# A change to a kernel

A Trainium2 kernel in Tile. Each change is traced through the code before it is run; then its result is given, and at the end why.

## The inputs

From the reference program:

~~~python
D_MODEL = 1024
BATCH = 1
SEQ = 256
DEPTH = 2
PLE_DIM = 256
N_MIXERS = 2
D_FF = 2816
FFN_HALF = 0.5
MLA_HEADS = 16
MLA_Q_RANK = 512
MLA_KV_RANK = 256
MLA_NOPE = 64
MLA_ROPE = 32
MLA_V = 64
ROPE_THETA = 10000.0
FOX_HEADS = 16
FOX_HEAD_DIM = 64
Q_BLOCK = 128
EPS = 1e-6
N_MLA_LAYERS = (DEPTH + N_MIXERS - 1) // N_MIXERS
N_FOX_LAYERS = DEPTH // N_MIXERS
DEPTH_2 = 1
CHUNK = 64
CONV_A_GROUPS = 8
CONV_A_GROUP_DIM = D_MODEL // 16
CONV_A_DIM = CONV_A_GROUPS * CONV_A_GROUP_DIM
CONV_A_WIDTH = 3
DN_HEADS = 4
DN_HEAD_DIM = D_MODEL // 8
DN_DIM = DN_HEADS * DN_HEAD_DIM
DN_CONV_WIDTH = 4
MIX_DIM = CONV_A_DIM + DN_DIM
IN_PROJ_DIM = 3 * CONV_A_DIM + 4 * DN_DIM + 2 * DN_HEADS
N_GROUPS = 4
EXPERTS_PER_GROUP = 8
N_EXPERTS = N_GROUPS * EXPERTS_PER_GROUP
TOP_K = 2
EXPERT_FF = D_MODEL // 2
MOE_BLOCK = 128
_drawn_inputs = setup_inputs
def setup_inputs(seed=0):
    out = dict(first_inputs(seed))
    for name, value in second_inputs(seed + 1).items():
        if name != "x":
            out[name + "_2"] = value
    return out
def setup_inputs(seed=0):
    import zlib
    import numpy as np
    out = dict(_drawn_inputs(seed))
    spreads = {}
    factors = {'dn_norm_g_2': 3.085, 'conv_a_norm_g_2': 2.703, 'ffn_norm_g_2': 2.696}
    for name, (base, spread) in spreads.items():
        noise = np.random.default_rng([zlib.crc32(name.encode()), seed]).standard_normal(out[name].shape)
        drawn = base * np.exp(spread * noise) if base else spread * noise
        out[name] = __import__('jax').numpy.asarray(drawn.astype(out[name].dtype))
    for name, factor in factors.items():
        out[name] = (out[name] * factor).astype(out[name].dtype)
    return out
~~~

## The kernel

This version passes the check below. Parts that the changes do not touch are left out, as marked.

~~~python
from contextlib import ExitStack
import numpy as np
import concourse.bass as bass
import concourse.tile as tile
from concourse import mybir
F32 = mybir.dt.float32
F32R = mybir.dt.float32r
BF16 = mybir.dt.bfloat16
I32 = mybir.dt.int32
AF = mybir.ActivationFunctionType
ALU = mybir.AluOpType
AX = mybir.AxisListType
PSUM = bass.MemoryType.PSUM
P = 128
T = 256
KD = 8
NFF = 22
EPS = 1e-6
CAP = 64
NWS = 4
MORE = (9, 3)
NEG = -1.0e30
_GV = [
# ... lines 24 to 28 left out
_RV = [("qrope", 32), ("krope", 32), ("bf", 16), ("dt", 4), ("alog", 4), ("invf", 16)]
_CV = [("ident", 128), ("ones", 128), ("triu", 128), ("tris", 128), ("cmask", 128),
       ("iota", CAP), ("rev", 8), ("rev4", 4)]
_C2 = [("ninf", 128), ("pinf", 128), ("lv0", 128), ("lvt", 6 * 128), ("sel", 2)]
_SW = [("kpe", 32), ("fox", 16), ("ba", 8), ("rt", 36)]
def _offs(cols):
    d, o = {}, 0
    for n, w in cols:
        d[n] = (o, w)
        o += w
    return d, o
GV, NGV = _offs(_GV)
RV, NRV = _offs(_RV)
CV, NCV = _offs(_CV)
C2, NC2 = _offs(_C2)
SW, NSW = _offs(_SW)
SHAPE = {"in": (8, 256), "out": (2, 1024), "proj": (2, 1024), "gate": (8, 256), "z": (8, 256), "uq": (4, 384),
# ... lines 46 to 74 left out
    def __init__(self, parts, nk, cols):
        self.parts, self.half, self.cols = parts, nk // 2, cols
    def _get(self, k, which):
        j = k % self.half
        return self.parts[k // self.half][which][:, j * self.cols:(j + 1) * self.cols]
    def hi(self, k):
        return self._get(k, 0)
    def lo(self, k):
        return self._get(k, 1)
class Pairs:
    def __init__(self, hi, lo):
        self.h, self.l = hi, lo
    def hi(self, k):
        return self.h[k // 2][:, k % 2]
    def lo(self, k):
        return self.l[k // 2][:, k % 2]
def bc_mid(a, n):
    return a.rearrange("p (o x) -> p o x", o=1).broadcast_to([a.shape[0], n, a.shape[1]])
def bc_last(a, n):
    return a.rearrange("p (x o) -> p x o", o=1).broadcast_to([a.shape[0], a.shape[1], n])
class Builder:
    def __init__(self, ctx, tc, ins, outs, stop=None):
        self.ctx, self.tc, self.nc = ctx, tc, tc.nc
        self.ins, self.outs, self.stop = ins, outs, stop
        ep = ctx.enter_context
        self.cp = ep(tc.tile_pool(name="cp", bufs=1))
        self.pp = ep(tc.tile_pool(name="pp", bufs=1, space=PSUM))
        self.rings = []
        self.ring(6)
        self.plan = stream_plan()
        self.pos = 0
        self.n = 0
    def ring(self, n):
        pool = self.ctx.enter_context(self.tc.tile_pool(name=f"wr{len(self.rings)}", bufs=n, side="right"))
        self.rings.append((pool, n))
        self.order = [p for p, n in self.rings for _ in range(n)]
        self.at = -1
    def raw(self):
        self.at += 1
        return self.order[self.at % len(self.order)].tile([P, 2048], F32, tag="raw", name=self.nm("raw"))
    def open_dense(self):
        self.dense = ExitStack()
        ep, tc = self.dense.enter_context, self.tc
        self.xp = ep(tc.tile_pool(name="xp", bufs=1))
        self.ws = ep(tc.tile_pool(name="ws", bufs=NWS))
        self.sp = ep(tc.tile_pool(name="sp", bufs=2))
    def nm(self, s):
        self.n += 1
        return f"{s}{self.n}"
    def ps(self):
        return self.pp.tile([P, 512], F32, tag="b", name=self.nm("pb"), bufs=2)
    def psf(self):
        return self.pp.tile([P, 512], F32, tag="f", name=self.nm("pf"), bufs=2)
    def ps2(self):
        return self.pp.tile([P, 2, 512], F32, tag="a", name=self.nm("pa"), bufs=2)
    def load_consts(self):
        nc, cp = self.nc, self.cp
        self.gv = cp.tile([P, NGV], F32, name="gv")
        self.h = [cp.tile([P, 2, T], F32, name=f"h{i}") for i in range(4)]
        self.cv = cp.tile([P, NCV], F32, name="cv")
        self.rv = cp.tile([P, NRV], F32, name="rv")
        self.pos_i = cp.tile([P, 2], I32, name="pos_i")
# ... lines 137 to 144 left out
    def more_consts(self):
        nc, cp = self.nc, self.cp
        self.identb = cp.tile([P, P], BF16, name="identb")
        self.maskb = cp.tile([P, P], BF16, name="maskb")
        nc.vector.tensor_copy(self.identb, self.ident)
        nc.vector.tensor_copy(self.maskb, self.c("cmask"))
        raw = self.raw()
        nc.scalar.dma_start(raw[:, :KD * NSW], self.ins["smallw"])
        self.swhi, self.swlo = {}, {}
        for n, (o, wd) in SW.items():
            v = raw[:, KD * o:KD * (o + wd)].rearrange("p (k c) -> p k c", k=KD)
            if n == "rt":
                self.rw = cp.tile([P, KD, wd], F32, name="rw")
                o, w_ = GV["ffn2nd"]
                nc.vector.tensor_mul(self.rw, v, bc_last(self.gv[:, o:o + w_], wd))
            else:
                self.swhi[n] = self.xp.tile([P, KD, wd], F32R, name=f"swh_{n}")
                self.swlo[n] = self.xp.tile([P, KD, wd], F32R, name=f"swl_{n}")
                self.split(self.swhi[n], self.swlo[n], v)
    def c(self, n):
        o, w = CV[n]
        return self.cv[:, o:o + w]
    def g(self, n, i=0):
        o, w = GV[n]
        return self.gv[:, o + i:o + i + 1]
    def r(self, n):
        o, w = RV[n]
        return self.rv[:, o:o + w]
    def w(self, *key):
# ... lines 174 to 179 left out
        raw = self.raw()
        nc.sync.dma_start(raw[:, :n], self.ins["wall"][i][:, :n])
        parts = []
        for s in range(2):
            hi = self.ws.tile([P, 1024], F32R, tag="whi", name=self.nm("whi"))
            lo = self.ws.tile([P, 1024], F32R, tag="wlo", name=self.nm("wlo"))
# ... lines 186 to 191 left out
    def on_pool(self, key, s):
        f, _, kind, i = key
        if kind in ("uq", "ukv"):
            return i > 0
        if kind == "qkv":
            return i > 2
        return kind == "wo" and s == 1 or f == "blk2" and kind not in ("dq", "wo") and s == 1
    def split(self, hi, lo, src, gain=None):
        nc = self.nc
        if gain is None:
            nc.scalar.copy(hi, src)
            nc.vector.tensor_tensor(lo, src, hi.bitcast(F32), ALU.subtract)
        else:
            nc.scalar.activation(hi, src, AF.Copy, scale=gain)
            nc.vector.scalar_tensor_tensor(lo, src, gain, hi.bitcast(F32), ALU.mult, ALU.subtract)
    def tri(self, out, a, b, first, last, skip=False):
        nc = self.nc
        kw = dict(skip_group_check=skip)
        nc.tensor.matmul(out, a[0], b[0], start=first, stop=False, **kw)
        nc.tensor.matmul(out, a[0], b[1], start=False, stop=False, **kw)
        nc.tensor.matmul(out, a[1], b[0], start=False, stop=last, **kw)
    def rsqrt(self, pool, src, inv, tag, mult=None):
        nc = self.nc
        n = src.shape[1]
        t = [pool.tile([P, n], F32, tag=f"{tag}{i}", name=self.nm(tag)) for i in range(3)]
        m, r, u = t
        nc.vector.tensor_scalar(m, src, inv, EPS, ALU.mult, ALU.add)
        nc.vector.tensor_single_scalar(u.bitcast(I32), m.bitcast(I32), 1, ALU.logical_shift_right)
        nc.vector.tensor_scalar(r.bitcast(I32), u.bitcast(I32), -1, 0x5F3759DF, ALU.mult, ALU.add)
        for _ in range(3):
            nc.vector.tensor_mul(u, r, r)
            nc.vector.scalar_tensor_tensor(u, u, -0.5, m, ALU.mult, ALU.mult)
            nc.vector.scalar_tensor_tensor(r, u, 1.5, r, ALU.add, ALU.mult)
        if mult is not None:
            nc.vector.tensor_scalar(r, r, mult, None, ALU.mult)
        return r
    def tok_bc(self, out, col):
        self.nc.tensor.matmul(out, col.broadcast_to([P, P]), self.ident, start=True, stop=True)
    def xtiles(self):
        hi = [self.xp.tile([P, 2, T], F32R, tag=f"xh{i}", name=self.nm("xh")) for i in range(4)]
        lo = [self.xp.tile([P, 2, T], F32R, tag=f"xl{i}", name=self.nm("xl")) for i in range(4)]
        return Pairs(hi, lo)
    def prep(self, gname, bc=True):
        nc = self.nc
        X = self.xtiles()
        for k in range(KD):
            self.split(X.hi(k), X.lo(k), self.h[k // 2][:, k % 2], self.g(gname, k))
        acc = self.sp.tile([P, 512], F32, tag="sqa", name=self.nm("sqa"), bufs=1)
        for i in range(4):
# ... lines 241 to 244 left out
            sq = self.sp.tile([P, 512], F32, tag="sq", name=self.nm("sq"))
# ... lines 246 to 248 left out
        rT = self.tok_rstd([acc], 1.0 / 1024)
# ... lines 250 to 254 left out
        rB = self.sp.tile([P, T], F32, tag="rB", name=self.nm("rB"))
        nc.scalar.copy(rB, pb[:, :T])
        return X, rB, rT
    def tok_rstd(self, ss, inv):
        nc = self.nc
        pt = self.ps()
        for i, a in enumerate(ss):
            for t in range(2):
                nc.tensor.matmul(pt[:, 2 * i + t:2 * i + t + 1], a[:, t * P:(t + 1) * P], self.ones[:, :1],
                                 start=True, stop=True)
        return self.rsqrt(self.sp, pt[:, :2 * len(ss)], inv, "rT")
    def proj(self, jobs, nk, outer=False):
        if outer:
            for k in range(nk):
                for out, a, b, opens in jobs:
                    self.tri(out, a(k), b(k), k == 0 and opens, k == nk - 1, skip=True)
        else:
            for out, a, b, _ in jobs:
                for k in range(nk):
                    self.tri(out, a(k), b(k), k == 0, k == nk - 1)
    def ws_jobs(self, out, w, X, k0=0, cols=(0, 1), opens=True):
        jobs = []
        for n, s in enumerate(cols):
            c = slice(s * P, (s + 1) * P)
            jobs.append((out[:, n * T:(n + 1) * T], lambda k, c=c: (w.hi(k)[:, c], w.lo(k)[:, c]),
                         lambda k: (X.hi(k0 + k), X.lo(k0 + k)), opens and n == 0))
        return jobs
    def xs_job(self, out, w, X, t, c=None, k0=0, wk0=0, opens=True):
        ts = slice(t * P, (t + 1) * P)
        c = slice(None) if c is None else c
        return (out, lambda k: (X.hi(k0 + k)[:, ts], X.lo(k0 + k)[:, ts]),
                lambda k: (w.hi(wk0 + k)[:, c], w.lo(wk0 + k)[:, c]), opens)
    def small(self, n, X):
        wd = SW[n][1]
        pt = self.ps()
        hi, lo = self.swhi[n], self.swlo[n]
        for t in range(2):
            ts = slice(t * P, (t + 1) * P)
            for k in range(KD):
                self.tri(pt[:, t * wd:(t + 1) * wd], (X.hi(k)[:, ts], X.lo(k)[:, ts]), (hi[:, k], lo[:, k]),
                         k == 0, k == KD - 1)
        return pt[:, :2 * wd].rearrange("p (t c) -> p t c", t=2)
    def add_h(self, i, ps, scale=1.0):
        h = self.h[i].rearrange("p k t -> p (k t)")
        if scale == 1.0:
            self.nc.vector.tensor_add(h, ps, h)
        else:
            self.nc.vector.scalar_tensor_tensor(h, ps, scale, h, ALU.mult, ALU.add)
    def ffn(self, f, l):
        with self.tc.tile_pool(name="fp", bufs=2) as fp:
            self.ffn_(fp, f, l)
    def ffn_(self, fp, f, l):
        nc = self.nc
        X, rB, _ = self.prep(f"{f}_{l}")
# ... lines 309 to 311 left out
        def out_pair(j):
            w = self.w(f, l, "out", j)
            ahi, alo = acts.pop(j)
            last = j == half - 1
            order = [(d, s) for d in range(KD) for s in range(2)] if last else [(d, s) for s in range(2) for d in range(KD)]
            for d, s in order:
                c = slice(d * P, (d + 1) * P)
                ts = slice(s * T, (s + 1) * T)
                self.tri(acc[d // 2][:, (d % 2) * T:(d % 2 + 1) * T], (w.hi(s)[:, c], w.lo(s)[:, c]),
                         (ahi[:, ts], alo[:, ts]), j == 0 and s == 0 and d % 2 == 0, last and s == 1, skip=True)
                if last and s == 1 and d % 2 == 1:
                    self.add_h(d // 2, acc[d // 2], 0.5)
        for j in range(half):
# ... lines 325 to 331 left out
            tt = fp.tile([P, 4, T], F32, tag="tt", name=self.nm("tt"))
# ... lines 333 to 335 left out
            ahi = fp.tile([P, 512], F32R, tag="ahi", name=self.nm("ahi"), bufs=4)
            alo = fp.tile([P, 512], F32R, tag="alo", name=self.nm("alo"), bufs=4)
# ... lines 338 to 343 left out
    def ple_load(self, pool, l):
        raw = self.raw()
        self.nc.scalar.dma_start(raw[:, :512], self.ins["pT"][l])
        hi = pool.tile([P, 2, T], F32R, tag="phi", name=self.nm("phi"))
        lo = pool.tile([P, 2, T], F32R, tag="plo", name=self.nm("plo"))
        self.split(hi.rearrange("p k t -> p (k t)"), lo.rearrange("p k t -> p (k t)"), raw[:, :512])
        self.XP = Pairs([hi], [lo])
    def ple(self, l):
        with self.tc.tile_pool(name="fp", bufs=2) as fp:
            self.ple_(fp, l)
    def ple_(self, fp, l):
        nc = self.nc
        w = self.w("ple", l, "proj", 0)
        pps = fp.tile([P, 4, 512], F32, tag="pps", name=self.nm("pps"), bufs=1)
# ... lines 358 to 362 left out
        X, rB, _ = self.prep(f"ple_{l}")
        for i in range(4):
            o = self.psf()
            self.proj(self.ws_jobs(o, self.w("ple", l, "gate", i), X), KD, outer=i == 0)
            a = fp.tile([P, 512], F32, tag="pa", name=self.nm("pa"))
# ... lines 368 to 371 left out
    def attn_qk(self, pool, q, aug=None, scale=None):
        nc = self.nc
        kw = dict(skip_group_check=True)
        S = self.ps2()
# ... lines 376 to 388 left out
        mx = pool.tile([P, 2, 2], F32, tag="mx", name=self.nm("mx"))
        nb = pool.tile([P, 2, 2], F32, tag="nb", name=self.nm("nb"))
        rs = pool.tile([P, 2, 2], F32, tag="rs", name=self.nm("rs"))
# ... lines 392 to 398 left out
        p = pool.tile([P, 2, 3 * P], F32, tag="pr", name=self.nm("pr"))
# ... lines 400 to 408 left out
    def attn_pv(self, pool, p, v, o):
        nc = self.nc
        pT = pool.tile([P, 2, 3 * P], F32, tag="pT", name=self.nm("pT"))
# ... lines 412 to 439 left out
    def wo(self, key, X, hf, dh):
        w = self.w(key, 0, "wo", 2 * hf + dh)
        for i in range(2):
            o = self.psf()
            self.proj(self.ws_jobs(o, w, X, k0=4 * hf, cols=(2 * i, 2 * i + 1)), 4)
            self.add_h(2 * dh + i, o)
    def rope(self, pool, x, nh):
        nc = self.nc
        t = [pool.tile([P, 2, nh, 16], F32, tag=f"ro{nh}_{i}", name=self.nm("ro")) for i in range(4)]
        cb, sb = [a.rearrange("p t (o f) -> p t o f", o=1).broadcast_to([P, 2, nh, 16]) for a in (self.cos, self.sin)]
        x1, x2 = x[:, :, :, 0:16], x[:, :, :, 16:32]
        nc.vector.tensor_mul(t[0], x1, cb)
        nc.vector.tensor_mul(t[1], x2, sb)
        nc.vector.tensor_mul(t[2], x1, sb)
        nc.vector.tensor_mul(t[3], x2, cb)
        nc.vector.tensor_sub(x1, t[0], t[1])
        nc.vector.tensor_add(x2, t[2], t[3])
    def angles(self):
        nc, cp = self.nc, self.cp
        posf = cp.tile([P, 2], F32, name="posf")
        nc.vector.tensor_copy(posf, self.pos_i)
        ang = cp.tile([P, 2, 16], F32, name="ang")
# ... lines 462 to 471 left out
        for nme, shift in (("sin", 0.0), ("cos", 0.25)):
            k = cp.tile([P, 2, 16], F32, name=f"k_{nme}")
            y = cp.tile([P, 2, 16], F32, name=f"y_{nme}")
# ... lines 475 to 487 left out
    def mla(self):
        nc, tc = self.nc, self.tc
        with tc.tile_pool(name="mla", bufs=2) as mp, tc.tile_pool(name="mla1", bufs=1) as m1:
# ... lines 491 to 496 left out
            C = Pairs([m1.tile([P, 2, T], F32R, name=f"czh{i}") for i in range(3)],
                      [m1.tile([P, 2, T], F32R, name=f"czl{i}") for i in range(3)])
            sq = mp.tile([P, 6, T], F32, tag="big", name=self.nm("sqz"), bufs=1)
# ... lines 500 to 505 left out
            rl = m1.tile([P, 4], F32, name="rl")
            kpe = m1.tile([P, 2, 1, 32], F32, name="kpe")
            sp1 = m1.tile([P, 2], F32, name="sp1")
            def latent_norms():
# ... lines 510 to 518 left out
                r2 = m1.tile([P, 2], F32, name="r2")
                ms = m1.tile([P, 4], F32, name="ms")
# ... lines 521 to 525 left out
            def shared_key():
                for t in range(2):
                    nc.scalar.activation(kpe[:, t, 0], pk[:, t], AF.Copy, scale=rT[:, t:t + 1])
                    s3 = mp.tile([P, 32], F32, tag="s3", name=self.nm("s3"))
                    nc.scalar.activation(s3, kpe[:, t, 0], AF.Square, accum_out=sp1[:, t:t + 1])
                nc.vector.tensor_mul(kpe[:, :, 0], kpe[:, :, 0], bc_mid(self.r("krope"), 2))
                self.rope(m1, kpe, 1)
            O = self.xtiles()
            G = {}
            wkv = {}
            def proj_q(g):
# ... lines 537 to 539 left out
                q = mp.tile([P, 2, 4, 96], F32, tag="q", name=self.nm("q"), bufs=3)
# ... lines 541 to 548 left out
            def proj_kv(g):
                k_ = mp.tile([P, 2, 4, 96], F32, tag="k", name=self.nm("k"), bufs=3)
                v = mp.tile([P, 2, 256], F32, tag="v", name=self.nm("v"), bufs=3)
                for t in range(2):
                    o = self.psf()
                    self.proj([self.xs_job(o, wkv[g // 2], C, t, k0=4, wk0=2 * (g % 2))], 2)
                    nc.scalar.activation(k_[:, t, :, 0:64], o[:, 0:256].rearrange("p (h d) -> p h d", h=4), AF.Copy,
                                         scale=rl[:, 2 + t:3 + t])
                    nc.scalar.activation(v[:, t], o[:, 256:512], AF.Copy, scale=rl[:, 2 + t:3 + t])
                G[g] += [k_, v]
            def norms(g):
                q, k_, _ = G[g]
                sq = mp.tile([P, 6, T], F32, tag="big", name=self.nm("sqh"), bufs=1).rearrange("p a b -> p (a b)")
                sq1 = sq[:, 0:768].rearrange("p (t h d) -> p t h d", t=2, h=4)
                sq2 = sq[:, 768:1280].rearrange("p (t h d) -> p t h d", t=2, h=4)
                ss = mp.tile([P, 2, 2, 4], F32, tag="ss", name=self.nm("ss"))
# ... lines 565 to 571 left out
                rq = mp.tile([P, 2, 4], F32, tag="rq", name=self.nm("rq"), bufs=3)
# ... lines 573 to 580 left out
            def trans(g):
                tr = []
                for src, gn in ((G[g][0], "mlaq"), (G[g][1], "mlak")):
                    d = mp.tile([96, 4, T], F32, tag=gn + "T", name=self.nm(gn))
# ... lines 585 to 597 left out
            def qk(p):
                g, jj = p // 2, p % 2
                tr = G[g][4]
                return self.attn_qk(mp, [(tr[0][:, 2 * jj + j], tr[1][:, 2 * jj + j]) for j in range(2)],
                                    scale=G[g][3][:, :, 2 * jj:2 * jj + 2])
            def pv(p, pr):
                v, jj = G[p // 2][2], p % 2
                self.attn_pv(mp, pr, lambda j, t: v[:, t, (2 * jj + j) * 64:(2 * jj + j + 1) * 64], (O.hi(p), O.lo(p)))
            def fill(p, place):
                g = p // 2
                if place == 0:
                    if g + 2 < 4:
                        (proj_q, proj_kv)[p % 2](g + 2)
                    if p % 2 == 1 and g + 1 < 4:
                        trans(g + 1)
                elif p % 2 == 1 and g + 2 < 4:
                    norms(g + 2)
# ... lines 615 to 623 left out
    def fox(self):
        nc, tc = self.nc, self.tc
        with tc.tile_pool(name="fox", bufs=2) as mp, tc.tile_pool(name="fox1", bufs=1) as m1, \
                tc.tile_pool(name="foxd", bufs=1, space=bass.MemoryType.DRAM) as dp:
            X, _, rT = self.prep("mix_1", bc=False)
            cd = dp.tile([4, 16, T], F32, name="cd")
            aug = m1.tile([P, 2, 4, T], F32R, name="aug")
            nc.gpsimd.memset(aug.bitcast(F32), 1.0)
            def decay():
                pf = self.small("fox", X)
                f = m1.tile([P, 2, 16], F32, name="ff")
                fa = m1.tile([P, 2, 16], F32, name="ffa")
# ... lines 636 to 645 left out
                rows = [m1.tile([16, T], F32R, name=n) for n in ("chi", "clo", "nhi", "nlo")]
# ... lines 647 to 655 left out
            O = Pairs([m1.tile([P, 2, T], F32R, name=f"foh{i}") for i in range(4)],
                      [m1.tile([P, 2, T], F32R, name=f"fol{i}") for i in range(4)])
            G = {}
            def group(g):
                G[g] = {"qk": mp.tile([P, 2, 2, 4, 64], F32, tag="qk", name=self.nm("qk"), bufs=3),
                        "v": mp.tile([P, 2, 256], F32, tag="v", name=self.nm("v"), bufs=3)}
            def job(g, n):
                o = self.ps2()[:, 0] if g + n == 0 else self.psf()
                w = self.w("fox", 0, "qkv", 3 * g + n)
                return o, [self.xs_job(o[:, t * T:(t + 1) * T], w, X, t, opens=t == 0) for t in range(2)]
            def evac(g, n, o):
                for t in range(2):
                    dst = G[g]["v"][:, t] if n == 2 else G[g]["qk"][:, n, t].rearrange("p h d -> p (h d)")
                    nc.scalar.activation(dst, o[:, t * T:(t + 1) * T], AF.Copy, scale=rT[:, t:t + 1])
            def project(g, n, outer=False):
                if g not in G:
                    group(g)
                o, j = job(g, n)
                self.proj(j, KD, outer)
                evac(g, n, o)
            def norms(g):
                sq = mp.tile([P, 16, 64], F32, tag="big", name=self.nm("sqh"))
                q16 = G[g]["qk"].rearrange("p a t h d -> p (a t h) d")
                ss = mp.tile([P, 16], F32, tag="ss", name=self.nm("ss"))
                nc.scalar.activation(sq, q16, AF.Square)
                nc.vector.tensor_reduce(ss, sq, AX.X, ALU.add)
                rr = self.rsqrt(mp, ss, 1.0 / 64, "hr")
                nc.vector.tensor_scalar(rr[:, 0:8], rr[:, 0:8], 64.0 ** -0.5, None, ALU.mult)
                nc.vector.tensor_mul(q16, q16, bc_last(rr, 64))
            def trans(g):
                tr = []
                for n, gn in ((0, "foxq"), (1, "foxk")):
                    d = mp.tile([P, 2, T], F32, tag=gn + "T", name=self.nm(gn))
# ... lines 689 to 700 left out
            def qk(p):
                g, jj = p // 2, p % 2
                tr = G[g]["tr"]
                rows = slice(32 * g, 32 * g + 4)
                return self.attn_qk(mp, [(tr[0][j * 64:(j + 1) * 64, jj], tr[1][j * 64:(j + 1) * 64, jj]) for j in range(2)],
                                    aug=lambda j: (aug[rows, 0, 2 * jj + j], aug[rows, 1, 2 * jj + j]))
            def pv(p, pr):
                v, jj = G[p // 2]["v"], p % 2
                self.attn_pv(mp, pr, lambda j, t: v[:, t, (2 * jj + j) * 64:(2 * jj + j + 1) * 64], (O.hi(p), O.lo(p)))
# ... lines 710 to 733 left out
    def blk2(self):
        nc, tc = self.nc, self.tc
        Y = None
        with tc.tile_pool(name="b2", bufs=2) as mp, tc.tile_pool(name="b21", bufs=1) as m1:
            c2 = m1.tile([P, NC2], F32, name="c2")
# ... lines 739 to 741 left out
            PAD = 3
            def h4(a):
                return a.rearrange("p (h k) -> p h k", h=4)
            def m512(n):
                return m1.tile([P, 512], F32, tag=n, name=n)
            def sm(n, w_=8):
                return m1.tile([P, w_], F32, name=n)
            def project(n, evac, outer=False):
                for i in range(2):
                    o = self.psf()
                    self.proj(self.ws_jobs(o, self.w("blk2", 0, n, i), X), KD, outer=outer and i == 0)
                    evac(i, o.rearrange("p (s t) -> p s t", s=2))
            def scaled(n, dst, outer=False):
                project(n, lambda i, o: nc.vector.tensor_mul(dst[:, 2 * i:2 * i + 2], o, bc_mid(rB, 2)), outer)
            def t4(a):
                return a.rearrange("p i (s t) -> p (i s) t", s=2)
            def padded(n, outer=False):
                cb = mp.tile([P, 4, PAD + T], F32, tag="cb", name=self.nm("cb"))
                nc.vector.memset(cb[:, :, 0:PAD], 0.0)
                scaled(n, cb[:, :, PAD:], outer)
                return cb
            def conv(y, cb, gname, k, first, stride):
                off = PAD + 1 - k
                for f in range(4):
                    nc.scalar.activation(y[:, f], cb[:, f, off:off + T], AF.Copy, scale=self.g(gname, first + f))
                    for j in range(1, k):
                        nc.vector.scalar_tensor_tensor(y[:, f], cb[:, f, off + j:off + j + T],
                                                       self.g(gname, stride * j + first + f), y[:, f], ALU.mult, ALU.add)
            def norm_cols(y, sel, ncol, inv, mult=None):
                pt = self.ps()
                for f in range(4):
                    for t in range(2):
                        c = (f * 2 + t) * ncol
                        nc.tensor.matmul(pt[:, c:c + ncol], y[:, f, t * P:(t + 1) * P], sel, start=True, stop=True)
                return self.rsqrt(mp, pt[:, :8 * ncol], inv, f"nc{ncol}", mult)
            def norm_bc(r):
                pb = self.ps2()
                pf = pb.rearrange("p i t -> p (i t)")
                for c in range(8):
                    self.tok_bc(pf[:, c * P:(c + 1) * P], r[:, c:c + 1])
                return t4(pb)
            def sq4():
                return m1.tile([P, 4, T], F32, tag="sq4", name=self.nm("sq4"))
            def front(ti, n, outer=False):
                cb = padded(n, outer)
                y = m1.tile([P, 4, T], F32, tag=n, name=n)
                conv(y, cb, "dnconv", 4, 4 * ti, 12)
                nc.scalar.activation(y, y, AF.Silu)
                if n == "dv":
                    return y, None
                sq = sq4()
                nc.scalar.activation(sq, y, AF.Square)
                return y, sq
            def normed(y, sq, mult):
                r = norm_cols(sq, self.ones[:, :1], 1, 1.0, mult)
                nc.vector.tensor_mul(y, y, norm_bc(r))
# ... lines 798 to 800 left out
            for t in range(2):
                ts = slice(4 * t, 4 * t + 4)
                nc.vector.tensor_scalar(beta[:, ts], pb[:, t, 0:4], rT[:, t:t + 1], None, ALU.mult)
                nc.vector.scalar_tensor_tensor(al[:, ts], pb[:, t, 4:8], rT[:, t:t + 1], self.r("dt"), ALU.mult, ALU.add)
            normed(qT, sqq, 128.0 ** -0.5)
            kT, sqk = front(1, "dk")
            nc.vector.scalar_tensor_tensor(ab, al, -1.0, al, ALU.mult, ALU.max)
            nc.scalar.activation(ab, ab, AF.Exp, scale=-1.0)
            nc.scalar.activation(beta, beta, AF.Exp, scale=-1.0)
            nc.scalar.activation(ea, self.r("alog"), AF.Exp)
            nc.scalar.activation(ab, ab, AF.Ln, bias=1.0)
            nc.vector.tensor_scalar(beta, beta, 1.0, None, ALU.add)
            nc.vector.reciprocal(beta, beta)
            nc.vector.scalar_tensor_tensor(al, al, 0.0, ab, ALU.max, ALU.add)
            nc.vector.scalar_tensor_tensor(al.rearrange("p (t h) -> p t h", t=2), al.rearrange("p (t h) -> p t h", t=2),
                                           -1.0, bc_mid(ea, 2), ALU.mult, ALU.mult)
            pg = self.ps()
            nc.tensor.matmul(pg[:, :8], self.c("triu"), al, start=True, stop=True)
            gc, eg, kd = sm("gc"), sm("eg", 4), sm("kd", 4)
            nc.vector.tensor_copy(gc, pg[:, :8])
            normed(kT, sqk, None)
            dec, decT = [m512("dec0"), m512("dec1")], [m512("decT0"), m512("decT1")]
            egb = m512("egb")
            for t in range(2):
                G = self.ps()
# ... lines 826 to 838 left out
            for t in range(2):
                nc.scalar.activation(decT[t], decT[t], AF.Exp)
                nc.scalar.activation(dec[t], dec[t], AF.Exp, scale=-1.0)
            inT, XX = decT, [m1.tile([P, 2, 512], F32, name=f"XX{t}") for t in range(2)]
            L = dec
# ... lines 844 to 858 left out
            for t in range(2):
                l0 = mp.tile([P, 512], F32, tag="P2", name=self.nm("l0"))
# ... lines 861 to 866 left out
            for l in range(1, 7):
                for t in range(2):
# ... lines 869 to 872 left out
                    P2 = mp.tile([P, 512], F32, tag="P2", name=self.nm("P2"))
# ... lines 874 to 885 left out
            XT = [XX[t][:, 1] for t in range(2)]
# ... lines 887 to 898 left out
            nc.vector.tensor_mul(h4(qd), qT[:, :, P:T], h4(egb))
            be = sm("be", 4)
            nc.vector.tensor_mul(be, beta[:, 4:8], eg)
            def per_head(f):
                o = self.ps()
                for h in range(4):
                    hs = slice(h * P, (h + 1) * P)
                    a, b = f(h, hs)
                    nc.tensor.matmul(o[:, hs], a, b, start=True, stop=True)
                return o
            vn0, S1 = [m1.tile([P, 512], F32, tag=f"dec{i}", name=n) for i, n in enumerate(("vn0", "S1"))]
            r1 = m1.tile([P, 512], F32, tag="egb", name="r1")
            vn1 = m1.tile([P, 512], F32, tag="kdec", name="vn1")
# ... lines 912 to 917 left out
            ah = m1.tile([P, 4, T], F32, name="ah")
# ... lines 919 to 921 left out
            ya = m1.tile([P, 4, T], F32, name="ya")
# ... lines 923 to 925 left out
            sz = m1.tile([P, 4, T], F32, tag="dq", name="sz")
            scaled("dz", sz)
            nc.scalar.activation(sz, sz, AF.Silu)
            sq = sq4()
            nc.scalar.activation(sq, ya, AF.Square)
            r = norm_cols(sq, cc["sel"], 2, 1.0 / 64)
            ex = m1.tile([P, 16, 64], F32, tag="sq4", name="ex")
# ... lines 933 to 939 left out
            Y = self.xtiles()
            for k in range(4):
                self.split(Y.hi(k), Y.lo(k), ya[:, k], self.g("convag", k))
            yb = m1.tile([P, 4, T], F32, tag="dv", name="yb")
            sq = sq4()
            for i in range(2):
# ... lines 946 to 954 left out
                pv = po.rearrange("p (s t) -> p s t", s=2)
                nc.scalar.activation(sq[:, 2 * i:2 * i + 2], pv, AF.Square)
                nc.vector.tensor_mul(yb[:, 2 * i:2 * i + 2], pv, sz[:, 2 * i:2 * i + 2])
            r = norm_cols(sq, self.ones[:, :1], 1, 1.0 / 128)
# ... lines 959 to 964 left out
    def moe(self):
        nc, tc = self.nc, self.tc
        with tc.tile_pool(name="moe", bufs=2) as mp, tc.tile_pool(name="moe1", bufs=1) as m1:
            def sm(shape, n):
                return m1.tile(shape, F32, name=n)
            gb = self.raw()
            nc.scalar.dma_start(gb[:, :1024], self.ins["gb"][:, 0:1024])
            self.ring(MORE[1])
            pl = self.ps2()[:, 0, 0:72].rearrange("p (t c) -> p t c", t=2)
# ... lines 974 to 978 left out
            for hf in range(2):
                for t in range(2):
# ... lines 981 to 984 left out
                    pts.append((t, hf, pt))
            ht = {}
            hg = m1.tile([P, 2, 1024], F32, name="hg")
            ssh = sm([P, 2, 2], "ssh")
            for t, hf, pt in pts:
                d = ht[t, hf] = self.h[2 * t + hf].rearrange("p k t -> p (k t)")
                nc.scalar.copy(d, pt)
            lg = sm([P, 2, 36], "lg")
            nc.vector.tensor_copy(lg, pl)
            def bl(a, n):
                return a.rearrange("p (t o) -> p t o", o=1).broadcast_to(list(a.shape) + [n])
# ... lines 996 to 998 left out
            def first_max(src, n, rev, pre):
                m, oh, mi = sm([P, 2], pre + "m"), sm([P, 2, n], pre + "oh"), sm([P, 2], pre + "mi")
                nc.vector.tensor_reduce(m, src, AX.X, ALU.max)
                nc.vector.tensor_tensor(oh, src, bl(m, n), ALU.is_equal)
                nc.vector.tensor_mul(oh, oh, rev)
                nc.vector.tensor_reduce(mi, oh, AX.X, ALU.max)
                nc.vector.tensor_tensor(oh, rev, bl(mi, n), ALU.is_equal)
                return m, oh
            gm, goh = first_max(gl, 4, rev4, "g")
            gob = goh.rearrange("p t (g o) -> p t g o", o=1).broadcast_to([P, 2, 4, 8])
            sel, el = sm([P, 2, 4, 8], "sel"), sm([P, 2, 8], "el")
            nc.vector.tensor_mul(sel, el4, gob)
            nc.vector.tensor_reduce(el, sel.rearrange("p t g e -> p t e g"), AX.X, ALU.add)
            m1_, oh1 = first_max(el, 8, rev8, "e1")
            e2 = sm([P, 2, 8], "e2")
            nc.vector.scalar_tensor_tensor(e2, oh1, NEG, el, ALU.mult, ALU.add)
            m2_, oh2 = first_max(e2, 8, rev8, "e2")
            me, M = sm([P, 2, 8], "me"), sm([P, 2, 4, 8], "M")
            nc.vector.tensor_add(me, oh1, oh2)
            def eb(a):
                return a.rearrange("p t (o e) -> p t o e", o=1).broadcast_to([P, 2, 4, 8])
# ... lines 1020 to 1024 left out
            nc.tensor.matmul(pr[:, 32:64], self.c("tris"), Mf[:, 1], start=False, stop=True)
            rk = sm([P, 2, 32], "rk")
            nc.vector.scalar_tensor_tensor(rk, pr[:, :64].rearrange("p (t e) -> p t e", t=2), 1.0, Mf, ALU.add, ALU.mult)
            nc.vector.tensor_scalar(rk, rk, -1.0, None, ALU.add)
            for t, hf, _ in pts:
                nc.vector.tensor_mul(hg[:, t, hf * 512:(hf + 1) * 512], ht[t, hf], gb[:, hf * 512:(hf + 1) * 512])
            for t, hf, _ in pts:
                sq = mp.tile([P, 512], F32, tag="ea", name=self.nm("msq"))
                nc.scalar.activation(sq, ht[t, hf], AF.Square, accum_out=ssh[:, t, hf:hf + 1])
            ms = sm([P, 2], "ms")
            nc.vector.tensor_add(ms, ssh[:, :, 0], ssh[:, :, 1])
            rT = self.rsqrt(m1, ms, 1.0 / 1024, "mrT")
            ge, gp = sm([P, 2, 4], "ge"), sm([P, 2], "gp")
            nc.vector.tensor_sub(ge, gl, bl(gm, 4))
            x2, g1, g2 = sm([P, 2], "x2"), sm([P, 2], "g1"), sm([P, 2], "g2")
            nc.vector.tensor_sub(x2, m2_, m1_)
            nc.vector.tensor_mul(x2, x2, rT)
            nc.scalar.activation(x2, x2, AF.Exp)
            for t in range(2):
                nc.scalar.activation(ge[:, t], ge[:, t], AF.Exp, scale=rT[:, t:t + 1], accum_out=gp[:, t:t + 1])
            nc.vector.scalar_tensor_tensor(g1, x2, 1.0, gp, ALU.add, ALU.mult)
            nc.vector.reciprocal(g1, g1)
            nc.vector.tensor_mul(g2, g1, x2)
            ga, GA = sm([P, 2, 8], "ga"), sm([P, 2, 4, 8], "GA")
            nc.vector.tensor_mul(oh1, oh1, bl(g1, 8))
            nc.vector.tensor_mul(oh2, oh2, bl(g2, 8))
            nc.vector.tensor_add(ga, oh1, oh2)
            nc.vector.tensor_mul(GA, gob, eb(ga))
            GAf = GA.rearrange("p t g e -> p t (g e)")
            mx, m0, mi = sm([P, 1], "ovm"), sm([1, 1], "ovs"), m1.tile([1, 1], I32, name="ovi")
            nc.vector.tensor_reduce(mx, rk.rearrange("p t e -> p (t e)"), AX.X, ALU.max)
            pt = self.ps()
            nc.tensor.transpose(pt[:1, :P], mx, self.ident)
            nc.vector.tensor_reduce(m0, pt[:1, :P], AX.X, ALU.max)
            nc.vector.tensor_copy(mi, m0)
            top = nc.values_load(mi[0:1, 0:1], min_val=-1, max_val=T)
            iota = self.c("iota")
            loads, cur = [(e, kk) for pr_ in range(16) for kk in range(6) for e in (2 * pr_, 2 * pr_ + 1)], {}
            ahead = len(self.order) - 4
            def load(i):
                while len(cur) < min(len(loads), i + ahead):
                    e, kk = loads[len(cur)]
                    raw = self.raw()
                    nc.sync.dma_start(raw, self.ins["eall"][e * 6 + kk])
                    cur[len(cur)] = raw
                return cur[i]
            def gather(p):
                oh = mp.tile([P, 2, 2 * CAP], F32, tag="oh", name=self.nm("oh"))
                og = mp.tile([P, 2, 2 * CAP], F32, tag="og", name=self.nm("og"))
                for t in range(2):
                    for e in range(2):
                        c, sl = slice(2 * p + e, 2 * p + e + 1), slice(e * CAP, (e + 1) * CAP)
                        nc.vector.tensor_scalar(oh[:, t, sl], iota, rk[:, t, c], rT[:, t:t + 1], ALU.is_equal, ALU.mult)
                        nc.vector.tensor_scalar(og[:, t, sl], iota, rk[:, t, c], GAf[:, t, c], ALU.is_equal, ALU.mult)
                xe = mp.tile([P, KD, 2 * CAP], F32, tag="xe", name=self.nm("xe"))
                for hf in range(2):
                    px = (self.ps, self.psf)[hf]()
                    for k in range(4):
                        for t in range(2):
                            nc.tensor.matmul(px[:, k * P:(k + 1) * P], hg[:, t, (4 * hf + k) * P:(4 * hf + k + 1) * P],
                                             oh[:, t], start=t == 0, stop=t == 1)
                    d = xe[:, 4 * hf:4 * hf + 4].rearrange("p k s -> p (k s)")
                    if hf == 0:
                        nc.scalar.copy(d, px)
                    else:
                        nc.vector.tensor_copy(d, px)
                pw = self.ps()
                for t in range(2):
                    nc.tensor.transpose(pw[:, t * P:(t + 1) * P], og[:, t], self.ident)
                gw = mp.tile([P, T], F32, tag="gw", name=self.nm("gw"))
                nc.vector.tensor_copy(gw, pw[:, :T])
                return xe, gw
            def halves(i, e, s, q):
                return cur[i + e][:, s * 1024 + q * 512:s * 1024 + (q + 1) * 512]
            nxt = gather(0)
            for p in range(16):
                xe, gw = nxt
                c0 = 12 * p
                pgu = self.ps2()
                for kk in range(4):
                    load(c0 + 2 * kk + 1)
                    for s in range(2):
                        k = 2 * kk + s
                        for q in range(2):
                            for e in range(2):
                                nc.tensor.matmul(pgu[e * 64:(e + 1) * 64, q], xe[:, k, e * CAP:(e + 1) * CAP],
                                                 halves(c0 + 2 * kk, e, s, q), start=k == 0, stop=k == KD - 1)
                a = mp.tile([P, 512], F32, tag="ea", name=self.nm("ea"))
                nc.scalar.activation(a, pgu[:, 0], AF.Silu)
                nc.vector.tensor_mul(a, a, pgu[:, 1])
                if p < 15:
                    nxt = gather(p + 1)
                pt = self.psf()
                for k in range(4):
                    nc.tensor.transpose(pt[:, k * P:(k + 1) * P], a[:, k * P:(k + 1) * P], self.ident)
                aT = mp.tile([P, 512], F32, tag="eaT", name=self.nm("eaT"))
                nc.vector.tensor_copy(aT, pt)
                py = self.ps2()
                for kk in range(2):
                    load(c0 + 8 + 2 * kk + 1)
                    for s in range(2):
                        k = 2 * kk + s
                        for q in range(2):
                            for e in range(2):
                                nc.tensor.matmul(py[e * 64:(e + 1) * 64, q], aT[:, k * P + e * 64:k * P + (e + 1) * 64],
                                                 halves(c0 + 8 + 2 * kk, e, s, q), start=k == 0, stop=k == 3)
                for q in range(2):
                    y = mp.tile([P, 512], F32, tag="ey", name=self.nm("ey"))
                    nc.scalar.copy(y, py[:, q])
                    for t in range(2):
                        pc = (self.ps, self.psf)[t]()
                        nc.tensor.matmul(pc, gw[:, t * P:(t + 1) * P], y, start=True, stop=True)
                        nc.vector.tensor_add(ht[t, q], pc, ht[t, q])
            self.overflow(top, m1, mp, rk, GAf, hg, rT, ht)
            fg = self.raw()
            nc.sync.dma_start(fg[:, :1024], self.ins["gb"][:, 1024:2048])
            sf = sm([P, 2, 2], "sf")
            og = [[mp.tile([P, 512], F32, tag=n, name=self.nm("fo")) for n in ("ey", "eaT")] for _ in range(2)]
            for q in range(2):
                for t in range(2):
                    sq = mp.tile([P, 512], F32, tag="ea", name=self.nm("fsq"))
                    nc.scalar.activation(sq, ht[t, q], AF.Square, accum_out=sf[:, t, q:q + 1])
            for t in range(2):
                nc.gpsimd.tensor_tensor(og[t][1], ht[t, 1], fg[:, 512:1024], ALU.mult)
            ms = sm([P, 2], "fms")
            nc.vector.tensor_add(ms, sf[:, :, 0], sf[:, :, 1])
            r = self.rsqrt(m1, ms, 1.0 / 1024, "frT")
            for t in range(2):
                nc.vector.scalar_tensor_tensor(og[t][0], ht[t, 0], r[:, t:t + 1], fg[:, 0:512], ALU.mult, ALU.mult)
                nc.scalar.activation(og[t][1], og[t][1], AF.Copy, scale=r[:, t:t + 1])
                for q in range(2):
                    (nc.sync, nc.scalar)[q].dma_start(self.outs["out"][t * P:(t + 1) * P, q * 512:(q + 1) * 512], og[t][q])
    def overflow(self, top, m1, mp, rk, GAf, hg, rT, ht):
        nc, tc = self.nc, self.tc
        with tc.If(top >= CAP):
            ov = m1.tile([P, 2, 32], F32, name="ovg")
            nc.vector.tensor_scalar(ov, rk, float(CAP), None, ALU.is_ge)
            nc.vector.tensor_mul(ov, ov, GAf)
            hT = []
            for t in range(2):
                x = mp.tile([P, KD, P], F32, tag="xe", name=self.nm("ohT"))
                for hf in range(2):
                    hn = mp.tile([P, 512], F32, tag="ea", name=self.nm("ohn"))
                    nc.vector.tensor_scalar(hn, hg[:, t, hf * 512:(hf + 1) * 512], rT[:, t:t + 1], None, ALU.mult)
                    pt = self.ps()
                    for k in range(4):
                        nc.tensor.transpose(pt[:, k * P:(k + 1) * P], hn[:, k * P:(k + 1) * P], self.ident)
                    nc.vector.tensor_copy(x[:, 4 * hf:4 * hf + 4].rearrange("p k t -> p (k t)"), pt)
                hT.append(x)
            with tc.For_i(0, 32, 1) as e:
                def load(kk):
                    raw = self.raw()
                    nc.sync.dma_start(raw.rearrange("p (o c) -> p o c", o=1),
                                      self.ins["eall"][bass.ds(e * 6 + kk, 1)].rearrange("o p c -> p o c"))
                    return raw
                pgu = [self.ps2() for _ in range(2)]
                for kk in range(4):
                    raw = load(kk)
                    for s in range(2):
                        k = 2 * kk + s
                        for t in range(2):
                            for q in range(2):
                                nc.tensor.matmul(pgu[t][:, q], hT[t][:, k],
                                                 raw[:, s * 1024 + q * 512:s * 1024 + (q + 1) * 512],
                                                 start=k == 0, stop=k == KD - 1)
                aT = []
                for t in range(2):
                    a = mp.tile([P, 512], F32, tag="ea", name=self.nm("oa"))
                    nc.scalar.activation(a, pgu[t][:, 0], AF.Silu)
                    nc.vector.tensor_mul(a, a, pgu[t][:, 1])
                    pt = self.ps()
                    for k in range(4):
                        nc.tensor.transpose(pt[:, k * P:(k + 1) * P], a[:, k * P:(k + 1) * P], self.ident)
                    b = mp.tile([P, 512], F32, tag="eaT", name=self.nm("oaT"))
                    nc.vector.tensor_copy(b, pt)
                    aT.append(b)
                py = [self.ps2() for _ in range(2)]
                for kk in range(2):
                    raw = load(4 + kk)
                    for s in range(2):
                        k = 2 * kk + s
                        for t in range(2):
                            for q in range(2):
                                nc.tensor.matmul(py[t][:, q], aT[t][:, k * P:(k + 1) * P],
                                                 raw[:, s * 1024 + q * 512:s * 1024 + (q + 1) * 512],
                                                 start=k == 0, stop=k == 3)
                for t in range(2):
                    for q in range(2):
                        d = ht[t, q]
                        nc.vector.scalar_tensor_tensor(d, py[t][:, q], ov[:, t, bass.ds(e, 1)], d, ALU.mult, ALU.add)
    def run(self):
# ... lines 1216 to 1218 left out
        def stage(name, fn, *a):
            fn(*a)
            if self.stop == name:
                for i in range(4):
                    nc.sync.dma_start(self.outs["dbg"][:, 2 * i:2 * i + 2], self.h[i])
                self.dense.close()
                return True
            return False
        for l in range(2):
# ... lines 1228 to 1234 left out
            with self.tc.tile_pool(name="ph", bufs=1) as ph:
# ... lines 1236 to 1244 left out
def _f(a):
    return np.asarray(a)
def _kt(w):
    k, n = w.shape
    return w.reshape(k // P, P, n).transpose(1, 0, 2)
def pack(I):
    A = {}
# ... lines 1252 to 1258 left out
    def col(v):
        return v.reshape(-1, P).T
    gq, gk = _f(I["mla_g_qn"])[0], _f(I["mla_g_kn"])[0]
    one = np.ones(64, np.float32)
    gv = {"qlat": col(_f(I["mla_g_q_lat"])[0]), "kvlat": col(_f(I["mla_g_kv_lat"])[0]),
          "mlaq": cat([gq[:64], one])[:, None], "mlak": cat([gk[:64], one])[:, None],
          "foxq": np.tile(_f(I["fox_g_qn"])[0], 2)[:, None], "foxk": np.tile(_f(I["fox_g_kn"])[0], 2)[:, None],
# ... lines 1266 to 1277 left out
    rv = {"qrope": gq[64:], "krope": gk[64:], "bf": _f(I["fox_b_f"])[0], "dt": _f(I["dn_dt_bias_2"])[0],
          "alog": _f(I["dn_a_log_2"])[0], "invf": invf}
    A["gb"] = np.ascontiguousarray(np.broadcast_to(cat([_f(I["ffn_norm_g_2"])[0], _f(I["final_norm_g_2"])])[None], (P, 2048)))
    A["rv"] = np.ascontiguousarray(np.broadcast_to(cat([rv[n] for n, _ in _RV])[None], (P, NRV)))
    i = np.arange(P)
# ... lines 1283 to 1300 left out
    plan = stream_plan()
    wall = np.empty((len(plan), P, 2048), np.float32)
    for n, (f, l, kind, i) in enumerate(plan):
        if kind == "in":
# ... lines 1305 to 1343 left out
def kernel(**inputs):
# ... lines 1345 to 1348 left out
    ins = {n: nc.dram_tensor(f"in_{n}", a.shape, mybir.dt.from_np(a.dtype), kind="ExternalInput").ap()
           for n, a in arrays.items()}
    outs = {"out": nc.dram_tensor("out_0", (T, 1024), F32, kind="ExternalOutput").ap()}
    with tile.TileContext(nc) as tc:
        with ExitStack() as ctx:
            Builder(ctx, tc, ins, outs).run()
    r = run_bass_kernel_spmd(nc, [{f"in_{n}": a for n, a in arrays.items()}], core_ids=[0])
    return r.results[0]["out_0"].reshape(1, T, 1024)
~~~

## The check

Each version is built for the chip and then run in the instruction-level simulator with its race detector on. The run must end, and the outputs must be finite and agree with the reference within bounds. A version can fail by a data race, a semaphore race, a deadlock, NaN or inf, wrong values, a read of memory that it has not written, or a refusal by the build. The simulator fills memory that was never written with NaN and refuses most reads of bytes that still belong to an earlier tile. Tile gives a tile its slot at its first write; tiles of one tag take their slots in the order in which the code first writes them, while other ready work may be reordered; a deadlock over slots is found when the kernel is built.

## Change 1, to the kernel above

~~~diff
--- before.py
+++ after.py
@@ -1060,7 +1060,7 @@
             top = nc.values_load(mi[0:1, 0:1], min_val=-1, max_val=T)
             iota = self.c("iota")
             loads, cur = [(e, kk) for pr_ in range(16) for kk in range(6) for e in (2 * pr_, 2 * pr_ + 1)], {}
-            ahead = len(self.order) - 4
+            ahead = 14
             def load(i):
                 while len(cur) < min(len(loads), i + ahead):
                     e, kk = loads[len(cur)]
@@ -1096,10 +1096,18 @@
                 return xe, gw
             def halves(i, e, s, q):
                 return cur[i + e][:, s * 1024 + q * 512:s * 1024 + (q + 1) * 512]
+            fg = hg.rearrange("p t d -> p (t d)")
+            sf = sm([P, 2, 2], "sf")
             nxt = gather(0)
             for p in range(16):
+                c0 = 12 * p
+                if p == 15:
+                    load(c0)
+                    assert len(cur) == len(loads) and len(self.order) >= 18
+                    self.overflow(top, m1, mp, rk, GAf, hg, rT, ht)
+                    nxt = gather(p)
+                    nc.scalar.dma_start(fg[:, 0:1024], self.ins["gb"][:, 1024:2048])
                 xe, gw = nxt
-                c0 = 12 * p
                 pgu = self.ps2()
                 for kk in range(4):
                     load(c0 + 2 * kk + 1)
@@ -1112,7 +1120,7 @@
                 a = mp.tile([P, 512], F32, tag="ea", name=self.nm("ea"))
                 nc.scalar.activation(a, pgu[:, 0], AF.Silu)
                 nc.vector.tensor_mul(a, a, pgu[:, 1])
-                if p < 15:
+                if p < 14:
                     nxt = gather(p + 1)
                 pt = self.psf()
                 for k in range(4):
@@ -1135,25 +1143,19 @@
                         pc = (self.ps, self.psf)[t]()
                         nc.tensor.matmul(pc, gw[:, t * P:(t + 1) * P], y, start=True, stop=True)
                         nc.vector.tensor_add(ht[t, q], pc, ht[t, q])
-            self.overflow(top, m1, mp, rk, GAf, hg, rT, ht)
-            fg = self.raw()
-            nc.sync.dma_start(fg[:, :1024], self.ins["gb"][:, 1024:2048])
-            sf = sm([P, 2, 2], "sf")
-            og = [[mp.tile([P, 512], F32, tag=n, name=self.nm("fo")) for n in ("ey", "eaT")] for _ in range(2)]
-            for q in range(2):
-                for t in range(2):
-                    sq = mp.tile([P, 512], F32, tag="ea", name=self.nm("fsq"))
-                    nc.scalar.activation(sq, ht[t, q], AF.Square, accum_out=sf[:, t, q:q + 1])
-            for t in range(2):
-                nc.gpsimd.tensor_tensor(og[t][1], ht[t, 1], fg[:, 512:1024], ALU.mult)
+                        if p == 15:
+                            sq = mp.tile([P, 512], F32, tag="ea", name=self.nm("fsq"))
+                            nc.scalar.activation(sq, ht[t, q], AF.Square, accum_out=sf[:, t, q:q + 1])
+                            if q == 1:
+                                nc.gpsimd.tensor_tensor(ht[t, 1], ht[t, 1], fg[:, 512:1024], ALU.mult)
             ms = sm([P, 2], "fms")
             nc.vector.tensor_add(ms, sf[:, :, 0], sf[:, :, 1])
             r = self.rsqrt(m1, ms, 1.0 / 1024, "frT")
             for t in range(2):
-                nc.vector.scalar_tensor_tensor(og[t][0], ht[t, 0], r[:, t:t + 1], fg[:, 0:512], ALU.mult, ALU.mult)
-                nc.scalar.activation(og[t][1], og[t][1], AF.Copy, scale=r[:, t:t + 1])
+                nc.vector.scalar_tensor_tensor(ht[t, 0], ht[t, 0], r[:, t:t + 1], fg[:, 0:512], ALU.mult, ALU.mult)
+                nc.scalar.activation(ht[t, 1], ht[t, 1], AF.Copy, scale=r[:, t:t + 1])
                 for q in range(2):
-                    (nc.sync, nc.scalar)[q].dma_start(self.outs["out"][t * P:(t + 1) * P, q * 512:(q + 1) * 512], og[t][q])
+                    (nc.sync, nc.scalar)[q].dma_start(self.outs["out"][t * P:(t + 1) * P, q * 512:(q + 1) * 512], ht[t, q])
     def overflow(self, top, m1, mp, rk, GAf, hg, rT, ht):
         nc, tc = self.nc, self.tc
         with tc.If(top >= CAP):
~~~

### Trace

1. The diff in order.
   - Hunk 1: `ahead` becomes the constant 14. It touches the ring tag "raw" in pools wr0, wr1 and wr2.
   - Hunk 2: `fg` becomes a view of `hg`, and `sf` is allocated before the loop. At p == 15 the code calls `load(180)`, asserts, runs `overflow`, then `gather(15)`, then a DMA of `gb[:, 1024:2048]` into `fg[:, 0:1024]` on the scalar queue.
   - Hunk 3: the prefetching gather runs only for p < 14.
   - Hunk 4: the late `overflow`, the raw for the final gain and the `og` tiles go. The squares move inside the last trip, and the final scaling is done in place in `ht`.

2. Does the constant 14 change the load schedule? The printed rings are `self.ring(6)` and `self.ring(MORE[1])` with `MORE = (9, 3)`. The call with `MORE[0]` falls in lines left out. With 6 + 9 + 3 = 18 entries, the old `len(self.order) - 4` was also 14. The added assert `len(self.order) >= 18` agrees with that sum. The other half of the assert follows from `load(180)`: min(192, 180 + 14) = 192, so `len(cur) == len(loads)`. Nothing printed contradicts either half.

3. Trips of the loads.
   - p = 0: `load(1)` fills indices 0..14; `load(3)` reaches 16, and so on.
   - p = 7: c0 = 84, and `load(85)` reaches 98.
   - p = 14: c0 = 168, and the last call, `load(179)`, reaches min(192, 193) = 192. Index 191 takes the ring place of 173, which pair 14's gate/up trips (168..175) read earlier in program order.

   So at p = 15 `load(180)` emits nothing new. The waits these loads need are on matmuls already written, and no cycle arises here.

4. Do overflow's raws now collide with the live tiles 180..191? `ring(MORE[1])` sets `self.at = -1`, so load n uses place n mod 18. The places of 180..185 are 0..5, all six slots of wr0. Those of 186..191 are 6..11, six of the nine slots of wr1. In overflow's body, four `load(kk)` and two `load(4 + kk)` make raws 192..197, places 12..17: three in wr1 and three in wr2. Totals are wr0 6/6, wr1 6 + 3 = 9/9, wr2 3/3. They reuse the slots of 174..179, whose last reads are pair 14's matmuls, before the If. The fit is exact, with no raw needing a tile that is read only after the If. This count is what keeps slots from deadlocking.

5. Do the twelve tiles survive the runtime branch? Their DMAs are written before `with tc.If(top >= CAP)` and their readers, `halves(180 + ..)`, after it. The tiles stay unreleased until those readers, so their bytes cannot be handed out inside. The waits come from Tile's tracking of each tile's accesses, whether or not the branch runs. The DMAs may still be in flight at the branch; the readers' wait on completion is generated for the tile access, not inferred from queue order. The Trainium skill's DMA page requires precisely a completion wait.

6. PSUM at the branch. `pgu = [self.ps2() for _ in range(2)]` needs both "a" buffers. Pair 14's `py` has been evacuated by `nc.scalar.copy(y, py[:, q])` in earlier code, and pair 15's `pgu` comes after overflow. Tag "b" (`ps`) and tag "f" (`psf`) hold only pair 14's `pc`, read by its adds. `gather(15)` runs after the branch, so its `px` and `pw` are not held across it. Each bank has its last reader ahead of the branch.

7. SBUF tags in mp, two slots each. Overflow takes two "xe" (`hT`). Without the move, gather(15)'s xe would hold one of them; hunk 3's `p < 14` removes that, and pair 14's xe is finished by its gate/up matmuls. "ea" and "eaT" in the loop follow pair 14's `a` and `aT`, both consumed. At p = 15 the `a` tile, then four `sq` tiles, rotate through "ea": `a` is released by the transposes and each `sq` after its own activation. "ey" holds `y` only.

8. Is every pair still gathered? Before the loop comes pair 0. Trips 0..13 produce pairs 1..14. Trip 14 leaves `nxt` at pair 14. Trip 15 sets `nxt = gather(p)` before `xe, gw = nxt`, so pair 15 gets its own tile. `c0 = 12 * p` moved above its first use. No trip uses a stale pair.

9. Is `hg` overwritten while still needed? The readers are gather's matmul `hg[:, t, ...]` and overflow's `hn`. Both are written before the DMA into `fg[:, 0:1024]`, which is `hg[:, 0, :]`. As `fg` is a rearranged access to the same tile, the write-after-read edges go to gather(15)'s matmuls and the branch. No later line reads `hg` as activations. `halves` and the second matmul read other tiles.

10. Are the gain bytes right? In pack, `A["gb"]` is `ffn_norm_g_2` followed by `final_norm_g_2`, so columns 1024:2048 are the final gain, 1024 wide. `ht[t, 0]` takes `fg[:, 0:512]` and `ht[t, 1]` takes `fg[:, 512:1024]`, matching the halves. Only written bytes of the new contents are read; columns 1024:2048 of `fg` are never used.

11. Last trip arithmetic. For q = 0, t = 0: add into `ht[0, 0]`, then Square with `accum_out=sf[:, 0, 0:1]`. Finally q = 1, t = 1: add, Square into `sf[:, 1, 1:2]`, then the gpsimd multiply in place. Does Square see the ungained value? Its read precedes the Pool write in code, and the same tile carries the edge. Overflow's adds precede pair 15's adds, and no later contribution follows the squares. Sums are only reordered, which is rounding.

12. Legality and output. The Pool multiply has SBUF operands only, elementwise on identical addresses. The vector `scalar_tensor_tensor` and the scalar Copy are in place with equal patterns. The Copy on ACT reads what Pool wrote, so an edge crosses engines there. Output DMAs read `ht[t, q]`, 512 columns each, after those writes. `sf` has all four columns written before `sf[:, :, 0]` is read.

13. Removed waits: the old `fg` raw (index 198) and the `og` slots vanish with their users, so nothing else depended on them. Space does not grow.

14. No fault followed from any step. The riskiest new access is the set of raws 180..191 held across overflow's raws; the count 6/6, 9/9, 3/3 closes it. Remaining doubt lies in the left-out ring call and in loads outstanding across the branch and loop. The forecast is that the version passes.

Verdict before the run: it passes the check (chance of passing: 83 in 100).

### Result

The version passed the check.

## Why change 1 passed

A near version deadlocked:

~~~text
DeadlockException: Deadlock detected!
Tile ohT2248_16450 (needed by I-16446, BassTileConditionalBlock from kernel.py::1160) is waiting for a slot of tag 'xe' of pool 'moe' (bufs=2); only 1 of that tag's slots is held (by xe2231_16374), but this control-flow block can't start until as many are free as its body uses.
If the tiles on a line above must be live at the same time, raise bufs= for their tag or give some of them another tag.
  line 1353, in kernel: with tile.TileContext(nc) as tc:
~~~

From that version to this one:

~~~diff
--- before.py
+++ after.py
@@ -1101,5 +1101,4 @@
             nxt = gather(0)
             for p in range(16):
-                xe, gw = nxt
                 c0 = 12 * p
                 if p == 15:
@@ -1107,5 +1106,7 @@
                     assert len(cur) == len(loads) and len(self.order) >= 18
                     self.overflow(top, m1, mp, rk, GAf, hg, rT, ht)
+                    nxt = gather(p)
                     nc.scalar.dma_start(fg[:, 0:1024], self.ins["gb"][:, 1024:2048])
+                xe, gw = nxt
                 pgu = self.ps2()
                 for kk in range(4):
@@ -1120,5 +1121,5 @@
                 nc.scalar.activation(a, pgu[:, 0], AF.Silu)
                 nc.vector.tensor_mul(a, a, pgu[:, 1])
-                if p < 15:
+                if p < 14:
                     nxt = gather(p + 1)
                 pt = self.psf()
~~~

The easiest place to break was the two-slot tag "xe" of pool `moe` around the moved `self.overflow(...)`. Its body creates two "xe" tiles, `x = mp.tile([P, KD, P], F32, tag="xe", ...)` for t = 0 and 1, and both live in `hT` through the `For_i`. The block therefore needs both slots free when it starts.

In the near version `if p < 15: nxt = gather(p + 1)` ran at p = 14, so pair 15's xe was written before the branch, while its readers, pair 15's gate/up matmuls, came after it. The message says just that: one slot is "held (by xe2231_16374)" and the block "can't start until as many are free as its body uses". The held tile is likely pair 15's xe, since pair 14's last reader precedes the branch. The holder waits for code behind the branch, and the branch waits for the holder.

Here `if p < 14:` stops the early gather, and `nxt = gather(p)` stands after `self.overflow(...)`. `xe, gw = nxt` moved below it, so pair 15 still gets its own tile. The rule, that a control-flow block needs its slots free before it starts, comes from the message.

The raws fit too: 180..185 hold wr0's six slots, 186..191 six of wr1's nine, and overflow's six take three in wr1 and three in wr2.

On a chip. No chip run of this version is shown, and a pass in the simulator leaves that open.

The trace in hindsight. Step 7 decided it: overflow takes two "xe", and `p < 14` keeps gather(15)'s xe from holding one. That is the fault the near version shows. Step 14 ranked the raws as riskiest; their count 6/6, 9/9, 3/3 recounts correctly, but the demonstrated risk was "xe".

Step 13 is right at "the old `fg` raw (index 198)": the old code called `overflow` first, so its six raws are 192..197 and `fg` is indeed the 199th raw after the ring reset, index 198; the number stands.

Steps 2 and 4 took wr1's nine slots from `MORE` and the left-out call; step 4's 18 places rest on that. The pass settles the doubt about raws held across the branch as far as the build and simulator go.

To carry over. When a conditional block is moved between the making and the last use of pooled tiles, count for each tag the slots its body uses against those held by tiles written before it and read after it.
